# A change to a kernel

A Trainium2 kernel in raw Bass for eight cores. Each change is traced through the code before it is run; then its result is given, and at the end why.

## The inputs

From the reference program:

~~~python
D_MODEL = 1024
BATCH = 1
SEQ = 1024
DEPTH = 1
N_POOL_GROUPS = 4
POOL_WINDOWS = (2, 4, 8, 16)
D_POOL = D_MODEL // 2
POOL_GROUP_DIM = D_POOL // N_POOL_GROUPS
HEAD_DIM = 64
D_ATTN = D_MODEL - D_POOL
N_HEADS = D_ATTN // HEAD_DIM
D_MIX = D_POOL + D_ATTN
D_IN = D_POOL + 3 * D_ATTN
D_FF = ((8 * D_MODEL // 3 + 255) // 256) * 256
CONV_WIDTH = 3
Q_BLOCK = 128
N_MOD = 6
EPS = 1e-6
kernel_name = "hybrid_pool_stickbreaking_convffn_adaln"
_drawn_inputs = setup_inputs
def setup_inputs(seed: int = 0) -> dict:
    key = jax.random.key(seed)
    ks = jax.random.split(key, 20)
    f32 = jnp.float32
    n = lambda k, shape, s: jax.random.normal(k, shape, f32) * s
    return {
        "x": n(ks[0], (BATCH, SEQ, D_MODEL), 1.0),
        "c": n(ks[1], (BATCH, D_MODEL), 1.0),
        "ada_w": n(ks[2], (DEPTH, D_MODEL, N_MOD * D_MODEL), 0.5 * D_MODEL ** -0.5),
        "ada_b": n(ks[3], (DEPTH, N_MOD * D_MODEL), 0.02),
        "norm1_g": 1.0 + n(ks[4], (DEPTH, D_MODEL), 0.05),
        "w_in": n(ks[5], (DEPTH, D_MODEL, D_IN), D_MODEL ** -0.5),
        "pool_w": n(ks[6], (DEPTH, N_POOL_GROUPS, POOL_GROUP_DIM, POOL_GROUP_DIM), POOL_GROUP_DIM ** -0.5),
        "pool_b": n(ks[7], (DEPTH, N_POOL_GROUPS, POOL_GROUP_DIM), 0.02),
        "pool_scale": 1.0 + n(ks[8], (DEPTH, D_POOL), 0.1),
        "q_norm_g": 1.0 + n(ks[9], (DEPTH, HEAD_DIM), 0.05),
        "k_norm_g": 1.0 + n(ks[10], (DEPTH, HEAD_DIM), 0.05),
        "attn_out_g": 1.0 + n(ks[11], (DEPTH, N_HEADS, HEAD_DIM), 0.05),
        "w_out": n(ks[12], (DEPTH, D_MIX, D_MODEL), D_MIX ** -0.5),
        "norm2_g": 1.0 + n(ks[13], (DEPTH, D_MODEL), 0.05),
        "w_up": n(ks[14], (DEPTH, D_MODEL, 2 * D_FF), D_MODEL ** -0.5),
        "conv_w": n(ks[15], (DEPTH, CONV_WIDTH, 2 * D_FF), CONV_WIDTH ** -0.5),
        "conv_b": n(ks[16], (DEPTH, 2 * D_FF), 0.02),
        "w_down": n(ks[17], (DEPTH, D_FF, D_MODEL), D_FF ** -0.5),
    }
def setup_inputs(seed=0):
    import zlib
    import numpy as np
    out = dict(_drawn_inputs(seed))
    spreads = {}
    factors = {'norm1_g': 3.821,
     'pool_b': 8.0,
     'pool_scale': 3.098,
     'q_norm_g': 8.0,
     'k_norm_g': 8.0,
     'attn_out_g': 5.294,
     'norm2_g': 3.852,
     'conv_b': 8.0}
    for name, (base, spread) in spreads.items():
        noise = np.random.default_rng([zlib.crc32(name.encode()), seed]).standard_normal(out[name].shape)
        drawn = base * np.exp(spread * noise) if base else spread * noise
        out[name] = __import__('jax').numpy.asarray(drawn.astype(out[name].dtype))
    for name, factor in factors.items():
        out[name] = (out[name] * factor).astype(out[name].dtype)
    return out
~~~

## The kernel

This version passes the check below. Parts that the changes do not touch are left out, as marked.

~~~python
from contextlib import ExitStack
import numpy as np
import concourse.bass as bass
from concourse import mybir
F32 = mybir.dt.float32
F32R = mybir.dt.float32r
BF16 = mybir.dt.bfloat16
ALU = mybir.AluOpType
ACT = mybir.ActivationFunctionType
AXIS = mybir.AxisListType
P = 128
CORES = 8
S = 1024
D = 1024
KT = D // P
DP = 512
GROUPS = 4
POOL_WINDOWS = (2, 4, 8, 16)
HEADS, HD = 8, 64
PAIRS = HEADS * HD // P
DFF = 2816
FT = DFF // P
NB = S // P
CONV_HALO = 2
HALO = 18
Q = P + CONV_HALO
OWN = P + HALO
QOFF = HALO - CONV_HALO
EPS = 1e-6
MASKED = -1e30
CH = 1024
HALF = 512
UNIT_HEADS = ((0, 3), (3, 6), (6, 8))
UNIT_COLS = tuple((a * Q, b * Q) for a, b in UNIT_HEADS)
NU = len(UNIT_HEADS)
# ... lines 36 to 43 left out
KBUFS = 5
# ... lines 45 to 49 left out
POOL_IN = 1
DOWN_LAG = 2
SUMS_IN = ((16, 17, 18, 19), (20, 21, 22, 23), (24, 25, 26, 27), (28, 29, 30, 31), (32, 33, 34, 35), (36, 37, 38, 39), (), ())
# ... lines 53 to 61 stand in the diff
    for name, n in fields:
        cols[name] = slice(end, end + n)
        end += n
    return cols, end
FIRST_COL, FIRST_END = columns_of(FIRST)
PAR_COL, PAR_END = columns_of(PAR)
TAB_COL, TAB_END = columns_of(TAB)
# ... lines 69 to 87 left out
def hybrid_layer(nc, w, cb, xb, xr, xo, first, par, tab, tab2, g2b, pw, out):
    with ExitStack() as ctx:
# ... lines 90 to 98 left out
        def new(name, shape, dt=F32):
            n = 4 if dt != BF16 else 2
            for d in shape[1:]:
                n *= d
# ... lines 103 to 109 stand in the diff
        mod_sum = new("mod_sum", [P, 5 * KT])
        modc = new("modc", [P, 5 * KT])
        gain = new("gain", [P, 2 * KT])
        qk_gain = new("qk_gain", [P, 1])
        x_own = new("x_own", [P, KT, OWN])
        ring = [new(f"ring{j}", [P, CH]) for j in range(RING0)]
# ... lines 116 to 118 left out
        ring += [at(f"ring{RING0 + j}", [P, CH], F32, kv_at + 4 * CH * j) for j in range(RING1)]
        x_at = take(2 * XBUFS * KT * P * 4)
        x_buf = lambda name, j, shape, dt, off=0: at(name, shape, dt, x_at + 4 * KT * P * j + off)
        x_hi = [x_buf(f"x_hi{b}", X_HOME[b][0], [P, KT, P], F32R) for b in range(NB)]
# ... lines 123 to 130 left out
        shift_b = new("shift_b", [P, 2 * HALF])
        q_pad = new("q_pad", [P, HEADS, Q])
# ... lines 133 to 139 left out
        ksum, krstd = new("ksum", [P, HEADS]), new("krstd", [P, HEADS])
        shift_sum = [at("shift_sum_k", [P, HALF], F32, k_at), at("shift_sum_v", [P, HALF], F32, kT_at + HALF * 4)]
        rstd_own = at("rstd_own", [P, OWN], F32, kT_at + HALF * 4)
        tab2_sb = at("tables2", [P, TAB2_END], F32, kn_at + HALF * 4)
# ... lines 144 to 151 stand in the diff
        qsq = at("qsq", [P, PAIRS * Q], F32, z_at)
        wpool, gate2_b = x_buf("wpool", 0, [P, GROUPS, P], F32), x_buf("gate2_b", 2, [P, D], F32)
        acc = [x_buf(f"gate2_acc{j}", 3, [P, 2, 256], F32, 2048 * j) for j in range(2)]
        osq = x_buf("osq", XBUFS + 4, [P, PAIRS * Q], F32)
        x2T, h2 = zbuf("x2T", 0), zbuf("h2", 1)
        sq2 = zbuf("sq2", 2)
# ... lines 158 to 166 left out
        ps = ctx.enter_context(nc.psum_tensor("ps", [P, 8, 512], F32))
        KP, VP, KTB, Z0, O0 = 0, 1, 2, 3, 6
        def c_(name, a=0, b=None):
            t, sl = ((par_sb, PAR_COL[name]) if name in PAR_COL else (tab_sb, TAB_COL[name]) if name in TAB_COL else
                     (first_sb, FIRST_COL[name]))
# ... lines 172 to 178 stand in the diff
        s_par, s_avg, s_tab, s_tab2 = sem("params_in"), sem("head_average_in"), sem("tables_in"), sem("copied_tables_in")
        s_xo, s_g2b, s_pw, s_out = (sem("x_own_in"), sem("gate2_bias_in"), sem("pool_weights_in"), sem("rows_stored"))
        s_ring = [sem(f"ring_in{j}") for j in range(len(ring))]
        s_fill, s_setup = sem("fills_done"), sem("constants_ready")
# ... lines 183 to 197 left out
        s_k, s_v, s_kev, s_vev = sem("k_in_psum"), sem("v_in_psum"), sem("k_rows_ready"), sem("v_rows_ready")
        s_kraw, s_vraw = sem("k_raw_out_of_psum"), sem("v_raw_out_of_psum")
        s_ksq, s_ksum, s_krstd, s_kn = sem("k_squared"), sem("k_square_sums"), sem("k_rstd"), sem("k_normed")
# ... lines 201 to 208 stand in the diff
        s_proj, s_x2, s_sq2, s_ms2, s_rstd2, s_h2a, s_h2 = (
            sem("out_proj_in_psum"), sem("x2_ready"), sem("x2_squared"), sem("x2_mean_squares"), sem("x2_rstd"),
# ... lines 211 to 241 left out
        def released(chunk):
# ... lines 243 to 249 left out
            return (({"xr": s_xsq, "ada": s_adasum, "down": s_wdlo, "out": s_proj, "gate": s_gate,
# ... lines 251 to 258 left out
        def uc(g):
            return slice(*UNIT_COLS[g])
# ... lines 261 to 266 stand in the diff
            return ps[:, (Z0 + 2, VP, O0, O0 + 1, KP)[b], :] if b < EARLY else unit_ps("k", b)
        def v_ps(b):
# ... lines 269 to 273 left out
        def quarter(j):
            return slice(256 * j, 256 * j + 256)
        def residual(engine, j):
            cols = quarter(j)
            return engine.tensor_tensor(out_rows[:, cols], out_rows[:, cols], x2_rows[:, cols], ALU.add)
# ... lines 279 to 289 left out
        def _(sp):
            sp.dma_start(c_row[:, :], cb).then_inc(s_cb, 16)
            n_w = 0
            for chunk in STREAM:
                j = slot_of[chunk]
                if chunk == ("out", OUT_FIRST):
                    sp.wait_ge(s_k, NB)
                    sp.wait_ge(s_v, NB)
                if prev_in[chunk] is not None:
                    for done in released(prev_in[chunk]):
                        sp.wait_ge(*done)
                if chunk[0] == "u":
                    sp.wait_ge(s_v, chunk[1] + 1)
                if chunk[0] in ROWS_IN:
                    src = xb[chunk[1] - 1] if chunk[0] == "x" else xr[chunk[1]]
# ... lines 305 to 307 left out
                sp.dma_start(ring[j][:, :], src).then_inc(s_ring[j], 16)
                if chunk == ("ada", 0):
                    sp.dma_start(par_sb[:, :], par).then_inc(s_par, 16)
                if chunk == ("wk", 0):
                    sp.dma_start(first_sb[:, :], first).then_inc(s_first, 16)
                if chunk == ("x", 2):
                    sp.dma_start(x_own[:, :, :], xo).then_inc(s_xo, 16)
# ... lines 315 to 323 stand in the diff
                    sp.dma_start(gate2_b[:, :], g2b).then_inc(s_g2b, 16)
            for j in range(QUARTERS):
                cols = quarter(j)
                sp.wait_ge(s_rows[j], 1)
                sp.dma_start(out[:, cols], out_rows[:, cols]).then_inc(s_out, 16)
            sp.wait_ge(s_out, 16 * QUARTERS)
        @block.gpsimd
        def _(pool):
            g_ = nc.gpsimd
            g_.memset(zeros_b[:, :], 0.0).then_inc(s_fill, 1)
            g_.memset(ones[:, :], 1.0).then_inc(s_fill, 1)
            g_.memset(q_pad[:, :, :], 0.0).then_inc(s_fill, 1)
# ... lines 336 to 340 left out
            def pooling():
                u, a, b = u_cols, win_a, win_b
                pool.wait_ge(s_ucols, 2)
                pool.wait_ge(s_tab, 16)
# ... lines 345 to 352 left out
                for win, g0 in ((a, 0), (b, 1)):
                    chained(g_.tensor_tensor(win[:, g0::2, QOFF:], win[:, g0::2, QOFF:], inv[:, g0::2, :], ALU.mult))
                    g_.tensor_tensor(u[:, g0::2, QOFF:], win[:, g0::2, QOFF:], u[:, g0::2, QOFF:],
                                     ALU.subtract).then_inc(s_pooled, 1)
            def gate2_sums(j):
                a, summed = acc[j % 2], GATE2_STEPS * j
                both = flat(a[:, :, :])
                for half in range(2):
                    chunk = ("gate2", 2 * j + half)
                    pool.wait_ge(*arrived(chunk))
                    blocks = raw(chunk).rearrange("p (k n) -> p k n", k=4)
# ... lines 364 to 386 left out
        def _(act):
            a_ = nc.scalar
# ... lines 389 to 410 left out
            def own_rstd():
                act.wait_ge(s_ms, 1)
                a_.activation(rstd_own[:, :], ps[:, KTB, 0:OWN], ACT.Ln, bias=EPS, scale=1.0 / D).then_inc(s_msread, 1)
                act.wait_ge(s_msread, 1)
                a_.activation(rstd_own[:, :], rstd_own[:, :], ACT.Exp, scale=-0.5).then_inc(s_rstd, 1)
# ... lines 416 to 421 left out
            def row_rstd(b):
                act.wait_ge(*arrived(("xr", b)))
                a_.activation(raw(("xr", b)), raw(("xr", b)), ACT.Square, accum_out=xss[:, b:b + 1]).then_inc(s_xsq, 1)
                act.wait_ge(s_xsq, b + 1)
                a_.activation(rstd_x[:, b:b + 1], xss[:, b:b + 1], ACT.Ln, bias=EPS, scale=1.0 / D).then_inc(s_rstdln, 1)
                act.wait_ge(s_rstdln, b + 1)
                a_.activation(rstd_x[:, b:b + 1], rstd_x[:, b:b + 1], ACT.Exp, scale=-0.5).then_inc(s_rstdx, 1)
            def shift_row(half):
                act.wait_ge(s_shps, half + 1)
                a_.activation(shift_b[:, HALF * half:HALF * half + HALF], ps[:, KTB, :], ACT.Identity).then_inc(s_shb, 1)
            def query_squares():
                act.wait_ge(s_qk, KT)
                for bank, n, lo in ((Z0, 3 * Q, 0), (Z0 + 1, Q, 3 * Q)):
                    a_.activation(qsq[:, lo:lo + n], ps[:, bank, 0:n], ACT.Square).then_inc(s_qsq, 1)
            def query_rstd():
                for j, (bank, n, lo) in enumerate(((Z0 + 2, 3 * Q, 0), (KTB, Q, 3 * Q))):
                    act.wait_ge(s_qms, j + 1)
                    a_.activation(qsq[:, lo:lo + n], ps[:, bank, 0:n], ACT.Ln, bias=EPS).then_inc(s_qrstd, 1)
                act.wait_ge(s_qrstd, 2)
                a_.activation(qsq[:, :], qsq[:, :], ACT.Exp, scale=-0.5).then_inc(s_qrstd, 1)
            def pooled_input(j, bank, a, b):
                act.wait_ge(s_used, (3, 4)[j])
                a_.activation(u_cols[:, a:b, :], ps[:, bank, 0:(b - a) * OWN].rearrange("p (g t) -> p g t", t=OWN),
                              ACT.Identity).then_inc(s_ucols, 1)
            def key_raw(b):
                act.wait_ge(s_k, K_NTH[b])
                a_.activation(k_rows[b][:, :], k_ps(b), ACT.Identity).then_inc(s_kraw, 1)
            def value_raw(b):
                act.wait_ge(s_v, b + 1)
                a_.activation(v_rows[b][:, :], v_ps(b), ACT.Identity).then_inc(s_vraw, 1)
# ... lines 452 to 458 stand in the diff
            def key_rstd(b):
                act.wait_ge(s_ksum, b + 1)
                if b:
                    act.wait_ge(s_kn, b)
                a_.activation(krstd[:, :], ksum[:, :], ACT.Ln, bias=EPS, scale=1.0 / HD).then_inc(s_krstd, 1)
                act.wait_ge(s_krstd, 2 * b + 1)
                a_.activation(krstd[:, :], krstd[:, :], ACT.Exp, scale=-0.5).then_inc(s_krstd, 1)
            def key_cols(b):
                act.wait_ge(s_kturn, b + 1)
                if b >= 2:
                    act.wait_ge(s_z, NU * (b - 1))
                a_.activation(kT[b % 2][:, :], ps[:, KTB, :], ACT.Identity).then_inc(s_kT, 1)
            def softlog(b):
                for g in range(NU):
                    act.wait_ge(s_z, NU * b + g + 1)
# ... lines 474 to 479 stand in the diff
                        a_.activation(soft[:, uc(g)], soft[:, uc(g)], ACT.Exp, scale=-1.0).then_inc(s_exp, 1)
                    if g:
                        act.wait_ge(s_exp, NU * b + g)
                        a_.activation(soft[:, uc(g - 1)], soft[:, uc(g - 1)], ACT.Ln, bias=1.0).then_inc(s_ln, 1)
            def weights(b):
                for g in range(NU):
                    act.wait_ge(s_e, NU * b + g + 1)
# ... lines 487 to 497 stand in the diff
            x_high(0)
            wk_high(1)
# ... lines 500 to 533 left out
            for b in range(NB):
# ... lines 535 to 538 left out
                if b + 1 < NB:
                    key_cols(b + 1)
                if 0 < b < 6:
                    key_squares(b + 2)
                    key_rstd(b + 2)
# ... lines 544 to 551 stand in the diff
                    key_rstd(2)
                    row_rstd(3)
                    row_rstd(4)
# ... lines 555 to 562 left out
            act.wait_ge(s_av, NB)
            for j in range(2):
                a_.activation(osq[:, 2 * Q * j:2 * Q * j + 2 * Q], ps[:, O0 + j, 0:2 * Q], ACT.Square).then_inc(s_osq, 1)
            for j in range(2):
                act.wait_ge(s_oms, j + 1)
                sl = osq[:, 2 * Q * j:2 * Q * j + 2 * Q]
                a_.activation(sl, ps[:, Z0 + j, 0:2 * Q], ACT.Ln, bias=EPS).then_inc(s_orstd, 1)
                act.wait_ge(s_orstd, 2 * j + 1)
                a_.activation(sl, sl, ACT.Exp, scale=-0.5).then_inc(s_orstd, 1)
            for m in range(KT):
                act.wait_ge(s_x2, m + 1)
                a_.activation(sq2[:, Q * m:Q * m + Q], x2T[:, Q * m:Q * m + Q], ACT.Square).then_inc(s_sq2, 1)
            act.wait_ge(s_ms2, 1)
            a_.activation(rstd2[:, :], ps[:, Z0 + 2, 0:Q], ACT.Ln, bias=EPS, scale=1.0 / D).then_inc(s_rstd2, 1)
            act.wait_ge(s_rstd2, 1)
            a_.activation(rstd2[:, :], rstd2[:, :], ACT.Exp, scale=-0.5).then_inc(s_rstd2, 1)
            act.preload_act_table_set("silu_and_others")
            act.wait_ge(s_first, 16)
            a_.activation(c_act[:, :], c_("c"), ACT.Silu).then_inc(s_cact, 1)
            for j in range(2):
                act.wait_ge(s_xturn, j + 1)
                a_.activation(x2_rows[:, 512 * j:512 * j + 512], ps[:, O0 + j, :], ACT.Identity).then_inc(s_xrows, 1)
            def conv_base(f, half, src, dst, ready):
# ... lines 586 to 589 left out
                a_.activation(dst[f % 2][:, :], src[:, CONV_HALO:], ACT.Identity,
                              scale=c_("conv_w", 2 * 2 * FT + j, 2 * 2 * FT + j + 1),
# ... lines 592 to 610 left out
        def _(dve):
            v_ = nc.vector
# ... lines 613 to 619 left out
                return v_.tensor_tensor(modc[:, a:a + KT], mod_sum[:, a:a + KT], c_("ada_b", a, a + KT), ALU.add)
# ... lines 621 to 627 left out
                v_.tensor_scalar(gain[:, k:k + 1], mod_sum[:, k:k + 1], modc[:, k:k + 1], c_("n1", k, k + 1), ALU.add,
                                 ALU.mult).then_inc(s_gain, 1)
# ... lines 630 to 632 left out
                v_.tensor_scalar(modc[:, n:n + 1], mod_sum[:, n:n + 1], c_("ada_b", n, n + 1), None,
                                 ALU.add).then_inc(s_shift, 1)
# ... lines 635 to 644 left out
            def x_low(b):
                dve.wait_ge(s_xhi, X_NTH[b])
                src, hi, lo = x_cols(b)
                v_.tensor_tensor(lo, src, hi.bitcast(F32), ALU.subtract).then_inc(s_xlo, 1)
# ... lines 649 to 662 left out
            def key_rows(b):
                rows = k_rows[b % KBUFS][:, :]
# ... lines 665 to 674 left out
                normed_rows(rows, src, b, slice(0, HALF)).then_inc(s_kev, 1)
            def value_rows(b):
# ... lines 677 to 684 left out
                normed_rows(v_rows[b][:, :], src, b, slice(HALF, 2 * HALF)).then_inc(s_vev, 1)
            def key_sums(b):
# ... lines 687 to 689 left out
                v_.tensor_reduce(ksum[:, :], ksq[b % 2][:, :].rearrange("p (h d) -> p h d", d=HD), AXIS.X,
                                 ALU.add).then_inc(s_ksum, 1)
            def key_norm(b):
                dve.wait_ge(s_krstd, 2 * b + 2)
# ... lines 694 to 720 stand in the diff
                    v_.tensor_scalar(mix[:, g, :], y_ps(g), c_("pool_b", g, g + 1), c_("pool_s", g, g + 1), ALU.add,
                                     ALU.mult).then_inc(s_mixp, 1)
            def gate2_quarter(j, f):
# ... lines 724 to 726 left out
                v_.tensor_tensor(gate2_b[:, cols], gate2_ps(f), gate2_b[:, cols], ALU.add).then_inc(s_g2, 1)
            def padded_queries():
                dve.wait_ge(s_qrstd, 3)
                dve.wait_ge(s_setup, 1)
                dve.wait_ge(s_fill, 3)
                for bank, n, m in ((Z0, 3, 0), (Z0 + 1, 1, 3)):
                    for par in range(2):
                        rows = slice(HD * par, HD * par + HD)
                        v_.scalar_tensor_tensor(out=q_pad[rows, 2 * m + par:2 * (m + n):2, :],
# ... lines 736 to 738 left out
                                                op0=ALU.mult, op1=ALU.mult).then_inc(s_qpad, 1)
# ... lines 740 to 744 left out
            chained(v_.tensor_scalar(modc[:, 0:KT], c_("ada_b", 0, KT), 1.0, None, ALU.add))
            v_.scalar_tensor_tensor(out=qk_gain[:, :], in0=c_("q_g"), scalar=HD ** -0.5, in1=c_("k_g"),
                                    op0=ALU.mult, op1=ALU.mult).then_inc(s_setup, 1)
# ... lines 748 to 769 left out
            v_.tensor_tensor(h_own[:, :, :], x_own[:, :, :], bc(rstd_own[:, :], [P, KT, OWN], 1),
                             ALU.mult).then_inc(s_ownnorm, 1)
            wv_low(3)
            shift_product("wk", 0)
            for k in range(1, KT):
                ada_sum(KT + k)
                shift_of(k)
                if k < 5:
                    wv_low(3 + k)
# ... lines 779 to 786 stand in the diff
                    dve.wait_ge(s_tab2, 16)
                    for b in range(2):
                        v_.tensor_copy(mask_b[b][:, :], tab2_sb[:, TAB2_COL[f"mask{b}"]]).then_inc(s_setup, 1)
# ... lines 790 to 794 left out
            padded_queries()
            key_sums(1)
# ... lines 797 to 804 stand in the diff
                    value_rows(7)
                elif b:
# ... lines 807 to 821 stand in the diff
                    value_rows(1)
                    for n in sums[1:3]:
# ... lines 824 to 826 left out
                    x_low(5)
                elif b == 1:
# ... lines 829 to 852 stand in the diff
            dve.wait_ge(s_osq, 1)
            for which in (GATE1, SHIFT2):
                add_bias(which).then_inc(s_mod, 1)
            chained(add_bias(SCALE2))
            v_.scalar_tensor_tensor(out=gain[:, KT:2 * KT], in0=modc[:, KT * SCALE2:KT * SCALE2 + KT], scalar=1.0,
                                    in1=c_("n2"), op0=ALU.add, op1=ALU.mult).then_inc(s_mod, 1)
            for p in range(PAIRS):
                dve.wait_ge(s_orstd, 2 * (p // 2) + 2)
                v_.scalar_tensor_tensor(out=mix[:, GROUPS + p, :], in0=ps[:, O0 + p // 2, Q * (p % 2):Q * (p % 2) + Q],
                                        scalar=c_("out_g", p, p + 1), in1=osq[:, Q * p:Q * p + Q], op0=ALU.mult,
                                        op1=ALU.mult).then_inc(s_mixo, 1)
            dve.wait_ge(s_mod, 3)
            for m in range(KT):
                dve.wait_ge(s_proj, min(3 * (m // 3) + 3, KT))
                v_.scalar_tensor_tensor(out=x2T[:, Q * m:Q * m + Q], in0=proj_ps(m),
                                        scalar=modc[:, KT * GATE1 + m:KT * GATE1 + m + 1], in1=x_own[:, m, QOFF:],
                                        op0=ALU.mult, op1=ALU.add).then_inc(s_x2, 1)
            def shifted(k):
# ... lines 871 to 873 left out
                v_.scalar_tensor_tensor(out=h2[:, sl], in0=h2[:, sl], scalar=modc[:, col:col + 1], in1=c_("keep"),
                                        op0=ALU.add, op1=ALU.mult).then_inc(s_h2, 1)
            dve.wait_ge(s_rstd2, 2)
            for k in range(KT):
                sl = slice(Q * k, Q * k + Q)
                v_.scalar_tensor_tensor(out=h2[:, sl], in0=x2T[:, sl], scalar=gain[:, KT + k:KT + k + 1], in1=rstd2[:, :],
                                        op0=ALU.mult, op1=ALU.mult).then_inc(s_h2a, 1)
# ... lines 881 to 935 left out
        def _(pe):
# ... lines 937 to 939 left out
            def add(dst, lhsT, rhs):
                return t_.matmul(dst, lhsT, rhs, start=False, stop=True, skip_group_check=True)
            def own_mean_squares():
                pe.wait_ge(s_fill, 2)
                pe.wait_ge(s_sq, 1)
                for k in range(KT):
                    mm = t_.matmul(ps[:, KTB, 0:OWN], ones[:, :], sq[:, k, :], start=(k == 0), stop=(k == KT - 1))
# ... lines 947 to 950 left out
            def column_tile(dst, chunk, moving):
                pe.wait_ge(*arrived(chunk))
                for k in range(KT):
                    mm = t_.matmul(dst, raw(chunk, k), moving(k), start=(k == 0), stop=(k == KT - 1))
# ... lines 955 to 963 left out
            def keys(b, k):
# ... lines 965 to 969 left out
                mm = products(b, k, k_ps(b), wk_hi, wk_lo)
                if k == KT - 1:
                    mm.then_inc(s_k, 1)
            def values(b, k):
# ... lines 974 to 977 left out
                mm = products(b, k, v_ps(b), wv_hi, wv_lo)
                if k == KT - 1:
                    mm.then_inc(s_v, 1)
# ... lines 981 to 983 left out
            def queries(k):
                pe.wait_ge(s_hown, k + 1)
                pe.wait_ge(*arrived(("q", k // 2)))
                for m in range(PAIRS):
                    mm = add(ps[:, Z0 + m // 3, Q * (m % 3):Q * (m % 3) + Q], half_of("q", k)[:, P * m:P * m + P],
                             h_own[:, k, QOFF:])
                mm.then_inc(s_qk, 1)
            def shift_row(half):
                pe.wait_ge(*((s_shk, s_shv)[half], KT))
                pe.wait_ge(*((s_msread, s_kT)[half], 1))
                t_.matmul(ps[:, KTB, :], ones[:, :], shift_sum[half][:, :], start=True, stop=True).then_inc(s_shps, 1)
            def query_means():
                pe.wait_ge(s_avg, 16)
                for j, (dst, n, lo) in enumerate(((Z0 + 2, 3 * Q, 0), (KTB, Q, 3 * Q))):
                    pe.wait_ge(s_qsq, j + 1)
                    pe.wait_ge(*((s_kev, 1) if j == 0 else (s_shb, 1)))
                    t_.matmul(ps[:, dst, 0:n], headavg, qsq[:, lo:lo + n], start=True, stop=True).then_inc(s_qms, 1)
            def turn_keys(b):
# ... lines 1002 to 1009 left out
                for p in range(PAIRS):
                    mm = t_.transpose(ps[:, KTB, P * p:P * p + P], kn[b % 2][:, P * p:P * p + P], ident)
                mm.then_inc(s_kturn, 1)
            def scores(b):
                pe.wait_ge(s_kT, b + 1)
# ... lines 1015 to 1020 stand in the diff
                        mm = t_.matmul(z, keys_of, q_pad[:, h, :], start=(h == h0), stop=True, skip_group_check=True)
                        if b < 2:
                            mm = add(z, ident_b[:, :], mask_b[b][:, :])
                    mm.then_inc(s_z, 1)
# ... lines 1025 to 1036 stand in the diff
                for h in range(HEADS):
                    p, rows = h // 2, slice(HD * (h % 2), HD * (h % 2) + HD)
                    mm = add(ps[rows, O0 + p // 2, Q * (p % 2):Q * (p % 2) + Q], v_rows[b][:, HD * h:HD * h + HD],
                             attn[:, Q * h:Q * h + Q])
                mm.then_inc(s_av, 1)
            def project(m, es):
                if 0 in es:
                    pe.wait_ge(*arrived(("out", m)))
                for e in es:
                    mm = add(proj_ps(m), raw(("out", m), e), mix[:, e, :])
                return mm
            pe.wait_ge(s_fill, 1)
# ... lines 1049 to 1073 left out
            query_means()
            for k in range(6, KT):
                values(3, k)
# ... lines 1077 to 1083 stand in the diff
            for k in range(2, KT):
                values(4, k)
            exponents(0)
            turn_keys(1)
            pe.wait_ge(s_vraw, 3)
            for g in range(GROUPS):
                pooled_input(g)
            for b in range(1, NB):
# ... lines 1092 to 1096 left out
                if b == 6:
                    pe.wait_ge(s_pooled, 2)
                    pe.wait_ge(s_pw, 16)
                    pe.wait_ge(s_kev, NB)
                    pe.wait_ge(s_vev, NB)
                    for g in range(GROUPS):
                        mm = t_.matmul(y_ps(g), wpool[:, g, :], u_cols[:, g, QOFF:], start=True, stop=True)
                    mm.then_inc(s_y, 1)
# ... lines 1105 to 1112 left out
                elif b == 6:
                    exponents(b)
                    pe.wait_ge(s_mixp, GROUPS)
# ... lines 1116 to 1119 left out
                else:
                    for m in (4, 5):
                        project(m, range(GROUPS))
                    pe.wait_ge(s_kT, NB)
# ... lines 1124 to 1135 left out
            for m in range(KT):
                pe.wait_ge(s_sq2, m + 1)
                mm = t_.matmul(ps[:, Z0 + 2, 0:Q], ones[:, :], sq2[:, Q * m:Q * m + Q], start=(m == 0), stop=(m == KT - 1))
            mm.then_inc(s_ms2, 1)
            for m in range(KT):
                mm = t_.transpose(ps[:, O0 + m // 4, P * (m % 4):P * (m % 4) + P],
# ... lines 1142 to 1144 left out
            def up(f, half):
# ... lines 1146 to 1151 left out
                mm = column_tile(dst, chunk, lambda k: h2[:, Q * k:Q * k + Q])
                if half and f in GATE2_IN:
                    mm = gate2_rows(GATE2_IN[f], f)
                mm.then_inc(s_gate if half == 0 else s_val, 1)
            def down(f):
# ... lines 1157 to 1159 left out
                for h in range(2):
                    for j, (a, b) in enumerate(parts):
# ... lines 1162 to 1164 left out
                        mm = t_.matmul(ps[:, KP + h, :], a[n][:, :], b[n][:, 512 * h:512 * h + 512],
                                       start=(f == 0 and j == 0), stop=(f == FT - 1 and j == 2))
                    if h or f == FT - 1:
                        mm.then_inc(s_down, 1)
            for kind in ("gate", "val"):
                pe.wait_ge(*arrived((kind, 0)))
            for k in range(KT):
                pe.wait_ge(s_h2, k + 1)
                for half, (kind, ready) in enumerate((("gate", s_gate), ("val", s_val))):
                    mm = t_.matmul(up_ps(0, half), raw((kind, 0), k), h2[:, Q * k:Q * k + Q], start=(k == 0),
                                   stop=(k == KT - 1))
                    if k == KT - 1:
                        mm.then_inc(ready, 1)
# ... lines 1178 to 1184 left out
def tiles(a, k):
    return np.ascontiguousarray(a.reshape(k, P, -1).transpose(1, 0, 2))
def lay_out(i):
    ada, w_in, w_out, w_up, w_dn = (np.asarray(i[n])[0] for n in ("ada_w", "w_in", "w_out", "w_up", "w_down"))
    def chunk(kind, n):
# ... lines 1190 to 1193 left out
        if kind == "gate2":
            j, half = divmod(n, 2)
            lo = D * ADA_ORDER[GATE2] + 256 * j
            return tiles(ada[512 * half:512 * half + 512, lo:lo + 256], 4)
        if kind in ("q", "wk", "wv"):
            lo = DP + HALF * ("q", "wk", "wv").index(kind)
            return tiles(w_in[2 * P * n:2 * P * n + 2 * P, lo:lo + HALF], 2)
# ... lines 1201 to 1203 left out
        return tiles(src[:, lo:lo + P], KT)
    w = np.stack([chunk(*c).reshape(P, CH) for c in STREAM if c[0] not in ROWS_IN])
    col = lambda a: np.asarray(a).reshape(-1, P).T
    ada_b = np.asarray(i["ada_b"])[0].reshape(6, D)
# ... lines 1208 to 1215 stand in the diff
        "k_g": np.tile(np.asarray(i["k_norm_g"])[0], 2)[:, None], "conv_w": col(i["conv_w"]), "conv_b": col(i["conv_b"]),
    }
    for name, a in fill.items():
        dst, cols = (par, PAR_COL) if name in PAR_COL else (tab, TAB_COL) if name in TAB_COL else (tab2, TAB2_COL)
        dst[:, cols[name]] = a
    g2b = np.ascontiguousarray(np.broadcast_to(ada_b[ADA_ORDER[GATE2]], (P, D)))
    cb = np.ascontiguousarray(np.broadcast_to(np.asarray(i["c"]).reshape(D), (P, D)))
    pw = np.ascontiguousarray(np.asarray(i["pool_w"])[0].transpose(1, 0, 2))
    first = np.concatenate([col(i["c"]), np.eye(P, dtype=np.float32)], 1)
    return w, cb, first, par, tab, tab2, g2b, pw
# ... lines 1226 to 1233 stand in the diff
    inv = [1.0 / np.where(pos >= 0, np.minimum(pos + 1, win), win) for win in POOL_WINDOWS]
    tab[:, TAB_COL["invcnt"]] = np.concatenate(inv).astype(np.float32)
    par[:, PAR_COL["expmask"]] = np.where(np.arange(NB) <= n, 0.0, MASKED)
    par[:, PAR_COL["valid"]] = 1.0 if n else 0.0
    tab[:, TAB_COL["keep"]] = np.where(pos >= 0, 1.0, 0.0)
    return xb, xr, xo, par, tab
def build_program(nc):
    n_w = sum(c[0] not in ROWS_IN for c in STREAM)
    shapes = {"w": (n_w, P, CH), "cb": (P, D), "xb": (NB - 1, P, CH), "xr": (NB, P, D), "xo": (P, KT, OWN),
              "first": (P, FIRST_END), "par": (P, PAR_END), "tab": (P, TAB_END), "tab2": (P, TAB2_END), "g2b": (P, D), "pw": (P, GROUPS, P)}
    aps = [nc.dram_tensor(name, shape, F32, kind="ExternalInput").ap() for name, shape in shapes.items()]
    out = nc.dram_tensor("rows", (P, D), F32, kind="ExternalOutput").ap()
    hybrid_layer(nc, *aps, out)
def kernel(**inputs):
    import concourse.bacc as bacc
    from concourse.bass_utils import run_bass_kernel_spmd
    w, cb, first, par, tab, tab2, g2b, pw = lay_out(inputs)
    xT = np.ascontiguousarray(np.asarray(inputs["x"])[0].T)
    maps = []
    for n in range(CORES):
        xb, xr, xo, par_n, tab_n = core_arrays(n, xT, par, tab)
# ... lines 1255 to 1260 left out
~~~

## The check

Each version is built for the chip and then run in the instruction-level simulator with its race detector on. The run must end, and the outputs must be finite and agree with the reference within bounds. A version can fail by a data race, a semaphore race, a deadlock, NaN or inf, wrong values, a read of memory that it has not written, or a refusal by the build. The simulator fills memory that was never written with NaN and refuses most reads of bytes that still belong to an earlier tile.

## Change 1, to the kernel above

~~~diff
--- before.py
+++ after.py
@@ -53,9 +53,9 @@
 OUT_FIRST = 5
 GATE2_IN = {6: 0, 9: 1, 12: 2, 15: 3}
 FIRST = (("c", KT), ("ident", P))
-PAR = (("expmask", NB), ("valid", 1), ("ada_b", 5 * KT), ("n1", KT), ("n2", KT), ("pool_b", GROUPS), ("pool_s", GROUPS),
+PAR = (("expmask", NB), ("edge", 2), ("valid", 1), ("ada_b", 5 * KT), ("n1", KT), ("n2", KT), ("pool_b", GROUPS), ("pool_s", GROUPS),
        ("out_g", PAIRS), ("q_g", 1), ("k_g", 1), ("conv_w", 3 * 2 * FT), ("conv_b", 2 * FT))
-TAB = (("headavg", P), ("tri", P), ("keep", Q), ("invcnt", GROUPS * Q))
+TAB = (("headavg", P), ("tri0", P), ("tri1", P), ("keep", Q), ("invcnt", GROUPS * Q))
 TAB2 = (("mask0", Q), ("mask1", Q))
 def columns_of(fields):
     cols, end = {}, 0
@@ -103,7 +103,6 @@
             return at(name, shape, dt, take(n))
         first_sb, par_sb, tab_sb = new("first", [P, FIRST_END]), new("params", [P, PAR_END]), new("tables", [P, TAB_END])
         ones = new("ones", [P, P])
-        negones = new("negones", [P, P], F32R)
         zeros_b, ident_b = new("zeros_b", [P, 512], BF16), new("ident_b", [P, P], BF16)
         mask_b = [new(f"mask_b{b}", [P, Q], BF16) for b in range(2)]
         c_act, c_row = new("c_act", [P, KT]), new("c_row", [P, D])
@@ -144,8 +143,8 @@
         u_cols = new("u_cols", [P, GROUPS, OWN])
         z_at = take(8 * HEADS * Q * 4)
         zbuf = lambda name, j, dt=F32: at(name, [P, HEADS * Q], dt, z_at + HEADS * Q * 4 * j)
-        soft, loss, later, attn = zbuf("soft", 0), zbuf("loss", 1), zbuf("later", 2), zbuf("attn", 3)
-        later_hi, later_lo = zbuf("later_hi", 6, F32R), zbuf("later_lo", 7, F32R)
+        soft, loss, carry, attn = zbuf("soft", 0), zbuf("loss", 1), zbuf("carry", 2), zbuf("attn", 3)
+        z_edge = zbuf("z_edge", 6)
         ring += [at(f"w_key{j}", [P, CH], F32, z_at + 4 * CH * j) for j in range(KT // 2)]
         ring += [at(f"w_value{j}", [P, CH], F32, z_at + 4 * CH * (KT // 2 + j)) for j in range(KT // 2)]
         ring += [x_buf(f"w_u{g}", g, [P, CH], F32) for g in range(GROUPS)]
@@ -172,7 +171,7 @@
             return t[:, sl.start + a:(sl.stop if b is None else sl.start + b)]
         def bc(ap, shape, axis):
             return ap.unsqueeze(axis).broadcast_to(shape)
-        ident, headavg, tri = c_("ident"), c_("headavg"), c_("tri")
+        ident, headavg, tris = c_("ident"), c_("headavg"), (c_("tri0"), c_("tri1"))
         def sem(name):
             return ctx.enter_context(nc.semaphore(name))
         s_cb, s_first = sem("c_rows_in"), sem("first_in")
@@ -201,8 +200,8 @@
         s_kturn, s_kT = sem("k_turned"), sem("kT_ready")
         s_z, s_abs, s_exp, s_ln, s_loss = (sem("scores_ready"), sem("abs_ready"), sem("exp_ready"), sem("softlog_ready"),
                                            sem("loss_ready"))
-        s_laterhi, s_laterlo = sem("later_hi_ready"), sem("later_lo_ready")
-        s_later, s_e, s_attn, s_av = sem("later_ready"), sem("exponent_ready"), sem("attn_ready"), sem("attn_used")
+        s_zedge, s_lossown = sem("edge_scores_ready"), sem("own_loss_ready")
+        s_carry, s_e, s_attn, s_av = sem("carry_ready"), sem("exponent_ready"), sem("attn_ready"), sem("attn_used")
         s_pool, s_pooled, s_y, s_mixp = (sem("pool_step"), sem("pooled_ready"), sem("pool_map_in_psum"),
                                          sem("pool_mix_ready"))
         s_osq, s_oms, s_orstd, s_mixo = sem("o_squared"), sem("o_mean_squares"), sem("o_rstd"), sem("o_mix_ready")
@@ -261,6 +260,8 @@
         def zps(g):
             a, b = UNIT_COLS[g]
             return ps[:, Z0 + g, 0:b - a]
+        def edge(b):
+            return slice(P - 32, P) if b % 2 else slice(0, 32)
         def unit_ps(kind, b):
             return ps[:, (KP, VP)[UNITS.index((kind, b)) % 2], :]
         def k_ps(b):
@@ -315,9 +316,9 @@
                 if chunk == ("ada", 12):
                     sp.dma_start(tab2_sb[:, :], tab2).then_inc(s_tab2, 16)
                 if chunk == ("ada", 14):
-                    sp.dma_start(tab_sb[:, 0:2 * P], tab[:, 0:2 * P]).then_inc(s_avg, 16)
+                    sp.dma_start(tab_sb[:, 0:3 * P], tab[:, 0:3 * P]).then_inc(s_avg, 16)
                 if chunk == ("xr", 4):
-                    sp.dma_start(tab_sb[:, 2 * P:], tab[:, 2 * P:]).then_inc(s_tab, 16)
+                    sp.dma_start(tab_sb[:, 3 * P:], tab[:, 3 * P:]).then_inc(s_tab, 16)
                 if chunk == ("out", 0):
                     sp.wait_ge(s_v, 7)
                     sp.dma_start(wpool[:, :, :], pw).then_inc(s_pw, 16)
@@ -452,7 +453,7 @@
             def key_squares(b):
                 act.wait_ge(s_kev, b + 1)
                 if b == 1:
-                    act.wait_ge(s_setup, 5)
+                    act.wait_ge(s_setup, 4)
                 if b >= 2:
                     act.wait_ge(s_kturn, b - 1)
                 a_.activation(ksq[b % 2][:, :], k_rows[b % KBUFS][:, :], ACT.Square).then_inc(s_ksq, 1)
@@ -474,6 +475,8 @@
                     if b:
                         act.wait_ge(s_loss, NU * (b - 1) + g + 1)
                     a_.activation(soft[:, uc(g)], zps(g), ACT.Abs).then_inc(s_abs, 1)
+                if b + 1 < NB:
+                    edge_scores(b)
                 for g in range(NU + 1):
                     if g < NU:
                         act.wait_ge(s_abs, NU * b + g + 1)
@@ -487,11 +490,12 @@
                     if b:
                         act.wait_ge(s_av, b)
                     a_.activation(attn[:, uc(g)], zps(g), ACT.Exp, bias=c_("expmask", b, b + 1)).then_inc(s_attn, 1)
-            def later_high(b):
+            def edge_scores(b):
                 for g in range(NU):
-                    act.wait_ge(s_later, NU * b + g + 1)
-                    act.wait_ge(s_e, NU * b + g + 1)
-                    a_.activation(later_hi[:, uc(g)], later[:, uc(g)], ACT.Identity).then_inc(s_laterhi, 1)
+                    if b:
+                        act.wait_ge(s_carry, NU * (b - 1) + g + 1)
+                    a_.activation(z_edge[edge(b), uc(g)], zps(g)[edge(b), :], ACT.Identity,
+                                  scale=c_("edge", b % 2, b % 2 + 1)[edge(b), :]).then_inc(s_zedge, 1)
             x_high(1)
             wk_high(0)
             x_high(2)
@@ -544,8 +548,6 @@
                 if b in (1, 2):
                     x_high(b + 5)
                 weights(b)
-                if b + 1 < NB:
-                    later_high(b)
                 if b == 0:
                     value_raw(4)
                     key_squares(2)
@@ -694,27 +696,38 @@
                 v_.tensor_tensor(kn[b % 2][:, :].rearrange("p (h d) -> p h d", d=HD),
                                  k_rows[b % KBUFS][:, :].rearrange("p (h d) -> p h d", d=HD),
                                  bc(krstd[:, :], [P, HEADS, HD], 2), ALU.mult).then_inc(s_kn, 1)
+            def own_loss(b, g):
+                dve.wait_ge(s_ln, NU * b + g + 1)
+                if b + 1 < NB:
+                    dve.wait_ge(s_zedge, NU * b + g + 1)
+                if b:
+                    dve.wait_ge(s_e, NU * (b - 1) + g + 1)
+                v_.scalar_tensor_tensor(out=loss[:, uc(g)], in0=zps(g), scalar=0.0, in1=soft[:, uc(g)], op0=ALU.max,
+                                        op1=ALU.add).then_inc(s_lossown if b else s_loss, 1)
+            def add_carry(b, g):
+                rows = edge(b - 1)
+                dve.wait_ge(s_lossown, NU * (b - 1) + g + 1)
+                v_.tensor_tensor(loss[rows, uc(g)], loss[rows, uc(g)], carry[rows, uc(g)],
+                                 ALU.subtract).then_inc(s_loss, 1)
             def losses(b):
+                if b == 0:
+                    for g in range(NU):
+                        own_loss(b, g)
+                else:
+                    own_loss(b, 0)
+                    own_loss(b, 1)
+                    add_carry(b, 0)
+                    own_loss(b, 2)
+                    add_carry(b, 1)
+                    add_carry(b, 2)
+            def carries(b):
+                rows = edge(b)
                 for g in range(NU):
-                    dve.wait_ge(s_ln, NU * b + g + 1)
-                    if b:
-                        dve.wait_ge(s_e, NU * (b - 1) + g + 1)
-                    v_.scalar_tensor_tensor(out=loss[:, uc(g)], in0=zps(g), scalar=0.0, in1=soft[:, uc(g)],
-                                            op0=ALU.max, op1=ALU.add).then_inc(s_loss, 1)
-            def later_sums(b):
-                for g in range(NU):
-                    if b:
-                        dve.wait_ge(s_loss, NU * b + g + 1)
-                        dve.wait_ge(s_laterlo, NU * (b - 1) + g + 1)
-                        v_.tensor_tensor(later[:, uc(g)], later[:, uc(g)], loss[:, uc(g)], ALU.add).then_inc(s_later, 1)
-                    else:
-                        dve.wait_ge(s_loss, g + 1)
-                        v_.tensor_copy(later[:, uc(g)], loss[:, uc(g)]).then_inc(s_later, 1)
-            def later_low(b):
-                for g in range(NU):
-                    dve.wait_ge(s_laterhi, NU * b + g + 1)
-                    v_.tensor_tensor(later_lo[:, uc(g)], later[:, uc(g)], later_hi[:, uc(g)].bitcast(F32),
-                                     ALU.subtract).then_inc(s_laterlo, 1)
+                    dve.wait_ge(s_e, NU * b + g + 1)
+                    dve.wait_ge(s_zedge, NU * b + g + 1)
+                    v_.scalar_tensor_tensor(out=carry[rows, uc(g)], in0=zps(g)[rows, :],
+                                            scalar=c_("edge", b % 2, b % 2 + 1)[rows, :], in1=z_edge[rows, uc(g)],
+                                            op0=ALU.mult, op1=ALU.subtract).then_inc(s_carry, 1)
             def pool_maps():
                 dve.wait_ge(s_y, 1)
                 for g in range(GROUPS):
@@ -779,8 +792,6 @@
                 shift_product("wk", k)
                 shift_product("wv", k - 1)
                 if k == 4:
-                    dve.wait_ge(s_fill, 2)
-                    v_.tensor_scalar(negones[:, :], ones[:, :], -1.0, None, ALU.mult).then_inc(s_setup, 1)
                     dve.wait_ge(s_first, 16)
                     v_.tensor_copy(ident_b[:, :], ident).then_inc(s_setup, 1)
                 if k == 5:
@@ -797,8 +808,6 @@
             key_norm(1)
             for b in range(NB):
                 sums = SUMS_IN[b]
-                if b:
-                    later_low(b - 1)
                 if b in (2, 3):
                     key_rows(b + 3)
                 elif b == 6:
@@ -807,15 +816,15 @@
                     for n in sums[:1]:
                         ada_sum(n)
                 losses(b)
-                if b + 1 < NB:
-                    later_sums(b)
                 if b == 6:
+                    carries(6)
                     pool_maps()
                 if 0 < b < 6:
                     key_sums(b + 2)
                 if b == 0:
                     key_rows(2)
                     value_rows(0)
+                    carries(0)
                     key_sums(2)
                     ada_sum(sums[0])
                     key_norm(2)
@@ -829,24 +838,28 @@
                     value_rows(2)
                     key_rows(4)
                     key_norm(3)
+                    carries(1)
                     x_low(6)
                     for n in sums[1:]:
                         ada_sum(n)
                     value_rows(3)
                 elif b == 2:
-                    x_low(7)
                     key_norm(4)
                     value_rows(4)
+                    carries(2)
+                    x_low(7)
                     for n in sums:
                         ada_sum(n)
                 elif b == 3:
                     key_rows(7)
                     key_norm(5)
+                    carries(3)
                     for n in sums:
                         ada_sum(n)
                 elif b < 6:
                     value_rows(b + 1)
                     key_norm(b + 2)
+                    carries(b)
                     for n in sums[1:]:
                         ada_sum(n)
             dve.wait_ge(s_adasum, 5 * KT)
@@ -1015,6 +1028,7 @@
                 for g, (h0, h1) in enumerate(UNIT_HEADS):
                     if b:
                         pe.wait_ge(s_attn, NU * (b - 1) + g + 1)
+                        pe.wait_ge(s_carry, NU * (b - 1) + g + 1)
                     for h in range(h0, h1):
                         z = ps[:, Z0 + g, Q * (h - h0):Q * (h - h0) + Q]
                         keys_of = kT[b % 2][:, P * (h // 2):P * (h // 2) + P]
@@ -1025,12 +1039,7 @@
             def exponents(b):
                 for g in range(NU):
                     pe.wait_ge(s_loss, NU * b + g + 1)
-                    mm = add(zps(g), tri, loss[:, uc(g)])
-                    if b:
-                        pe.wait_ge(s_laterlo, NU * (b - 1) + g + 1)
-                        add(zps(g), negones[:, :], later_hi[:, uc(g)])
-                        mm = add(zps(g), negones[:, :], later_lo[:, uc(g)])
-                    mm.then_inc(s_e, 1)
+                    add(zps(g), tris[b % 2], loss[:, uc(g)]).then_inc(s_e, 1)
             def outputs(b):
                 pe.wait_ge(s_vev, b + 1)
                 pe.wait_ge(s_attn, NU * b + NU)
@@ -1077,7 +1086,7 @@
             turn_keys(0)
             for k in range(2):
                 values(4, k)
-            pe.wait_ge(s_setup, 5)
+            pe.wait_ge(s_setup, 4)
             pe.wait_ge(s_qpad, 4)
             scores(0)
             shift_row(1)
@@ -1208,8 +1217,9 @@
     r, t = np.arange(P)[:, None], np.arange(Q)[None, :]
     par, tab, tab2 = (np.zeros((P, end), np.float32) for end in (PAR_END, TAB_END, TAB2_END))
     fill = {
-        "tri": np.where(r >= r.T, -1.0, 0.0), "headavg": (r // HD == r.T // HD) / float(HD),
-        "mask0": np.where(r + CONV_HALO >= t, MASKED, 0.0), "mask1": np.where(r >= P - CONV_HALO + t, MASKED, 0.0),
+        "tri0": np.where(r >= r.T, -1.0, 0.0), "tri1": np.where(r <= r.T, -1.0, 0.0), "headavg": (r // HD == r.T // HD) / float(HD),
+        "mask0": np.where(r + CONV_HALO >= t, MASKED, 0.0), "mask1": np.where(P - 1 - r >= P - CONV_HALO + t, MASKED, 0.0),
+        "edge": np.concatenate([r == 0, r == P - 1], 1),
         "ada_b": np.concatenate([col(ada_b[v]) for v in ADA_ORDER[:5]], 1),
         "n1": col(i["norm1_g"]), "n2": col(i["norm2_g"]), "pool_b": col(i["pool_b"]), "pool_s": col(i["pool_scale"]),
         "out_g": col(i["attn_out_g"]), "q_g": np.tile(np.asarray(i["q_norm_g"])[0], 2)[:, None],
@@ -1226,8 +1236,9 @@
 def core_arrays(n, xT, par, tab):
     shifted = np.zeros((D, S), np.float32)
     shifted[:, S - P * (n + 1):] = xT[:, :P * (n + 1)]
-    xb = np.stack([tiles(shifted[:, S - P * (b + 1):S - P * b], KT).reshape(P, CH) for b in range(1, NB)])
-    xr = np.stack([np.ascontiguousarray(shifted[:, S - P * (b + 1):S - P * b].T) for b in range(NB)])
+    blocks = [shifted[:, S - P * (b + 1):S - P * b][:, ::-1 if b % 2 else 1] for b in range(NB)]
+    xb = np.stack([tiles(np.ascontiguousarray(a), KT).reshape(P, CH) for a in blocks[1:]])
+    xr = np.stack([np.ascontiguousarray(a.T) for a in blocks])
     xo = tiles(shifted[:, S - OWN:], KT)
     par, tab = par.copy(), tab.copy()
     pos = P * n - CONV_HALO + np.arange(Q)
~~~

### Trace

1. The diff, hunk by hunk.
- Fields: `edge` (2 columns) joins PAR; `tri` becomes `tri0`, `tri1` in TAB.
- `negones` is removed. `later` becomes `carry` (z slot 2), `later_hi` becomes `z_edge` (slot 6), and slot 7 loses `later_lo`.
- `s_laterhi`, `s_laterlo`, `s_later` go; `s_zedge`, `s_lossown`, `s_carry` arrive.
- `edge(b)` gives rows 0:32 for even b and 96:128 for odd b.
- The table DMAs split at 3P. Waits on `s_setup` drop from 5 to 4.
- ACT: `edge_scores` replaces `later_high` and runs inside `softlog`.
- DVE: `own_loss`, `add_carry` and `carries` replace the running sum. `x_low(7)` moves later.
- PE: `scores` waits for `s_carry`; `exponents` is one matmul per unit.
- Host: odd blocks are reversed, along with `mask1`.

2. Does the algebra still hold? Block 0 is in normal order and `tri0` is -1 for r >= c, so row 0 of bank Z0+g becomes z - total. `carries(0)` forms zps*edge - z_edge, which is -total at row 0 and 0 on rows 1..31. `add_carry(1)` uses `edge(0)`, and loss[0] minus (-total) adds the total. Block 1 is reversed, so its row 0 is its latest key, and `tri1` (r <= c) includes row 0 in every column. Its row 127 is its earliest key; `edge(1)` is 96:128 and column 1 selects row P-1. Block 2 has row 127 as its latest key and `tri0` includes it. The chain closes through block 7.

3. Are keys, values and norms reversed together? `xb` and `xr` both come from `blocks`, so projected rows and `rstd_x` share the order. Values come from the same columns, so the key sum in `outputs` is permutation-safe. Block 0 is unreversed, matching the unreversed `xo`. `mask1` uses P-1-r. The slice parses as step -1 or 1.

4. Can masking give NaN or cancellation? For t = 0..2, row 0 of block 0 is -1e30. All its losses are 0, so zps - z_edge is 0, the true total. On non-edge rows -1e30 * 0 is -0, which is finite. In block 1, row 127 is unmasked. With q and k gains near 8, scores have a spread near 64 and totals may reach tens of thousands, where an fp32 step is about 0.002. Weights that matter have totals of a few hundred, with far smaller steps. `tri` and `loss` are F32 operands, so no split is needed.

5. `s_setup`: `qk_gain` 1, `ident_b` 1, two masks make 4. The waits for 4 match. `wait_ge(s_fill, 2)` left with `negones`; PE has its own wait before reading `ones`.

6. Who writes the new table columns? `edge` rides in the PAR DMA. PE reaches `s_z` only after `s_qpad`, which needs DVE's `qk_gain`, built from the same DMA; ACT's read follows `s_z`. The DMA of 0:3P covers `tri1`, and `query_means` waits on `s_avg`. The remainder starts at `keep`.

7. Does the earlier write to `z_edge` meet live weights? Slot 6 spans bytes 24960..29120 after z_at, overlapping `w_value2` (24576..28672) and `w_value3`. Their low parts and shift products are DVE work before `padded_queries` in program order; the printed loop includes `shift_product("wv", k - 1)`. PE waits `s_qpad` 4 before `scores(0)`, and `edge_scores(0)` follows `s_z`. The Trainium skill calls the VectorE queue strict FIFO. Hi/lo storage is left out, but slot 6 was already overwritten in block 0 by `later_hi` while value units 5..7 were still to come.

8. Same-engine read after write on `carry`: `add_carry(b)` waits only on `s_lossown`. Is the write by `carries(b-1)` complete? `own_loss(b)` waits `s_ln`, which follows `s_abs` and `s_z(b)`; PE issued those scores after `s_carry` reached NU*(b-1)+g+1. This also covers b=7, where no edge copy runs. For loss itself, `s_lossown` is 1,2,3 at b=1 and 19,20,21 at b=7, matching the waits.

9. Other hazards. `own_loss(b,g)` waits `s_e` of b-1 before overwriting loss. `edge_scores(b)` waits `s_carry` of b-1 before overwriting z_edge. `own_loss` waits `s_zedge`, so the exponent matmul cannot overwrite scores being copied. `scores(b+1)` waits for both `s_attn` and `s_carry`. Carry rows alternate between quadrants. The carry calls run for b=0..6, giving 21 increments; the wait at b=7, g=2 is exactly 21.

10. Partition legality: loss and carry both start at 0 or both at 96, so no two-quadrant DVE input arises. `carries` takes one PSUM tensor, one SBUF tensor and an SBUF pointer, all in that quadrant. Columns stay inside one bank: 3*130 = 390.

11. Deadlock: `carries(0)` follows `key_rows(2)` and `value_rows(0)`, whose products precede `scores(1)`. `carries(1)` follows `key_norm(3)`, whose ACT work precedes `weights(1)`. `carries(6)` precedes `pool_maps`, and PE issues `exponents(6)` before waiting `s_mixp`. `carries(3)` follows `key_rows(7)`, and `x_low(7)` follows `carries(2)`. Both are safe if keys(7) is issued after exponents(2) and before scores(4); UNITS and those PE lines are left out, so this stays open. The DVE order, with key_rows(6) opening block 3 and key_rows(7) inside it, is consistent with that placement.

12. Bank sharing: `weights(b)` on ACT and `carries(b)` on DVE both wait `s_e` and both read bank Z0+g. Is anything ordering them? No printed wait does when DVE is early; both are reads. The Trainium skill's PSUM page says that even two reads in one bank × quadrant collide on silicon. As a data race no write is involved, so the values are the same in either order. Whether the checker flags read against read is not shown, and it is the largest remaining risk.

13. Space: PAR gains 8 bytes, TAB gains 512 and `negones` frees 512, so growth is 8 bytes per partition before rounding. The total cannot be formed.

14. Weighing: the arithmetic, counts, reuse and quadrants close. The riskiest new access is `add_carry` reading `carry`, closed by `pe.wait_ge(s_carry, NU * (b - 1) + g + 1)` through s_z and s_ln. The read-read bank overlap and the hidden placement of keys(7) keep doubt. The forecast is a pass, with a bank conflict as the main alternative.

Verdict before the run: it passes the check (chance of passing: 75 in 100).

### Result

The version failed with a data race.

~~~text
PsumBankConflict: PSUM bank conflict (core 0): Activation READ(ps) and the earlier DVE READ(ps) both use PSUM bank 3, partitions 0-31, and nothing orders them: the earlier instruction is DVE instruction #91 and engine Activation is only synchronized with DVE instructions through #88.
Prior Instruction I-1653 : DVE TensorScalarPtr wait:S[edge_scores_ready]>=1 out=[dt.float32@carry_140_set:[[1040, 32], [1, 390]]] in=[dt.float32@ps_set+1536:[[4096, 32], [1, 390]], dt.float32@params_50_set+8:[[257, 32], [1, 1]], dt.float32@z_edge_142_set:[[1040, 32], [1, 390]]] op0=AluOpType.mult reverse0=False op1=AluOpType.subtract reverse1=False apply_transpose=False is_tensor_scalar_addr=False is_scalar_tensor_tensor=True is_tensor_tensor_scan=False negate_second_output=False  update:S[carry_ready]++1
Current Instruction I-746 : ACT Activation wait:S[exponent_ready]>=1 out=[dt.float32@attn_141_set:[[1040, 128], [1, 390]]] in=[dt.float32@ps_set+1536:[[4096, 128], [1, 390]], dt.float32@params_50_set:[[257, 128], [1, 1]], 1, 0] func=ActivationFunctionType.Exp  update:S[attn_ready]++1
~~~

## Trying a fix

Step 12 found it: DVE #91 is `carries(0)`, the ACT instruction `weights(0)`, both g=0 in bank 3 (1536/512). ACT, ordered only through #88, needs `s_carry`. That wait makes `carries(3)` precede `key_rows(7)`, whose row statistics ACT computes in left-out lines.

~~~diff
--- before.py
+++ after.py
@@ -490,4 +490,6 @@
                     if b:
                         act.wait_ge(s_av, b)
+                    if b + 1 < NB:
+                        act.wait_ge(s_carry, NU * b + g + 1)
                     a_.activation(attn[:, uc(g)], zps(g), ACT.Exp, bias=c_("expmask", b, b + 1)).then_inc(s_attn, 1)
             def edge_scores(b):
@@ -852,7 +854,7 @@
                         ada_sum(n)
                 elif b == 3:
+                    carries(3)
                     key_rows(7)
                     key_norm(5)
-                    carries(3)
                     for n in sums:
                         ada_sum(n)
~~~

Each `weights(b)` read follows the `carries(b)` read of its unit; counts run 1 to 21, and block 7 waits for none. `carries` needs only `s_e` and `s_zedge`, both issued before `weights(b)` in ACT's order. The new risk is a deadlock if DVE work ahead of another `carries(b)`, such as `key_rows(2)`, needs ACT work after `weights(b)`, or if `exponents(3)` needs `key_rows(7)`. A left-out overlap may also show. A pass is likelier. Chance of passing: 76 in 100.

The patched version passed the check.

The run confirms the wait and the moved line together; the patched version was not run on a chip. The wait cures the fault and gives up the overlap of each unit's two reads. "That wait makes `carries(3)` precede `key_rows(7)`" is too strong: the wait does not require that order by itself. The move rests on a guess at left-out lines and was not tested alone. The try's "both issued before `weights(b)` in ACT's order" is wrong about `s_e`: PE's `exponents` raises it, and only `edge_scores`, which raises `s_zedge`, is ACT work. What ACT issues before `weights(b)` for `s_e` is the `softlog` work that the losses need. DVE now waits for `exponents(3)` before `key_rows(7)`.

## Why change 1 failed

The deciding rule is in the message and in the Trainium skill's PSUM page: two engines on one bank and 32-partition quadrant must be ordered, reads included. Before the change ACT alone read the bank after `s_e`; DVE's later sums read `loss` in SBUF, so there was no second reader to order against it. By the same page a chip would be harmed when the reads overlap: status 1004 and wrong data in colliding reads.

The trace in hindsight. Step 12 reached the exact pair and went wrong in closing it. It wrote "As a data race no write is involved, so the values are the same in either order", after naming the rule that reads collide. The PSUM page says colliding readers mostly get wrong data, so the values need not be the same, and the checker reported this read against a read as a data race. The two waits, both on `s_e` at `NU * b + g + 1`, showed the missing edge before the run.

Step 9 holds: `scores(b+1)` waits for both `s_attn` and `s_carry`, but that orders PE after each reader, not the readers with each other. Step 14 demoted a found fault to a doubt.

Step 7's numbers stand: `w_value2` begins at 4096 * 6 = 24576 and ends at 28672, and slot 6, from 4160 * 6 = 24960 to 29120, overlaps it and `w_value3`. Its remark that the removed `later_hi` used the slot in block 0 is support for the reuse, not a proof by itself. The patched version passed with that reuse unchanged.

To carry over. When a change gives a PSUM bank a second reader on another engine, look for an order between the two readers wherever they share a quadrant, by a direct wait or by a chain of waits through other engines. A shared wait on the producer's semaphore does not order them by itself, and on trn2 reads by two engines of one bank and quadrant collide when they overlap.
